# A change to a kernel

A Trainium2 kernel in raw Bass. Each change is traced through the code before it is run; then its result is given, and at the end why.

## The inputs

From the reference program:

~~~python
D_MODEL = 4096
BATCH = 1
SEQ = 256
DEPTH = 1
HGRN_HEADS = 16
HGRN_KEY_DIM = 128
HGRN_VAL_DIM = 128
HGRN_KEY_WIDTH = HGRN_HEADS * HGRN_KEY_DIM
HGRN_VAL_WIDTH = HGRN_HEADS * HGRN_VAL_DIM
CHUNK = 64
CONV_WIDTH = 2048
CONV_GROUPS = 16
CONV_K = 3
SPLIT_SIZES = (
    HGRN_KEY_WIDTH,
    HGRN_KEY_WIDTH,
    HGRN_VAL_WIDTH,
    HGRN_VAL_WIDTH,
    CONV_WIDTH,
    CONV_WIDTH,
    CONV_WIDTH,
    CONV_WIDTH,
    D_MODEL,
    D_MODEL,
)
IN_COLS = sum(SPLIT_SIZES)
EPS = 1e-6
kernel_name = "hgrn2_shortconv_gated_hybrid"
_drawn_inputs = setup_inputs
def setup_inputs(seed: int = 0) -> dict:
    key = jax.random.key(seed)
    ks = jax.random.split(key, 12)
    f32 = jnp.float32
    x = jax.random.normal(ks[0], (BATCH, SEQ, D_MODEL), f32)
    norm_w = 1.0 + 0.02 * jax.random.normal(ks[1], (DEPTH, D_MODEL), f32)
    w_in = jax.random.normal(ks[2], (DEPTH, D_MODEL, IN_COLS), f32) * D_MODEL ** -0.5
    lb_logits = 0.5 * jax.random.normal(ks[3], (DEPTH + 1, HGRN_KEY_WIDTH), f32)
    hgrn_norm_w = 1.0 + 0.02 * jax.random.normal(ks[4], (DEPTH, HGRN_VAL_DIM), f32)
    conv_w = jax.random.normal(ks[5], (DEPTH, CONV_K, CONV_WIDTH), f32) * CONV_K ** -0.5
    w_branch_a = jax.random.normal(ks[6], (DEPTH, HGRN_VAL_WIDTH, D_MODEL), f32) * HGRN_VAL_WIDTH ** -0.5
    w_branch_b = jax.random.normal(ks[7], (DEPTH, CONV_WIDTH, D_MODEL), f32) * CONV_WIDTH ** -0.5
    gate_bias = 0.01 * jax.random.normal(ks[8], (DEPTH, 2, D_MODEL), f32)
    w_out = jax.random.normal(ks[9], (DEPTH, D_MODEL, D_MODEL), f32) * D_MODEL ** -0.5
    final_norm_w = 1.0 + 0.02 * jax.random.normal(ks[10], (D_MODEL,), f32)
    return {"x": x, "norm_w": norm_w, "w_in": w_in, "lb_logits": lb_logits,
            "hgrn_norm_w": hgrn_norm_w, "conv_w": conv_w, "w_branch_a": w_branch_a,
            "w_branch_b": w_branch_b, "gate_bias": gate_bias, "w_out": w_out,
            "final_norm_w": final_norm_w}
def setup_inputs(seed=0):
    import zlib
    import numpy as np
    out = dict(_drawn_inputs(seed))
    spreads = {}
    factors = {'norm_w': 3.142, 'hgrn_norm_w': 64.0, 'gate_bias': 25.331, 'final_norm_w': 8.137}
    for name, (base, spread) in spreads.items():
        noise = np.random.default_rng([zlib.crc32(name.encode()), seed]).standard_normal(out[name].shape)
        drawn = base * np.exp(spread * noise) if base else spread * noise
        out[name] = __import__('jax').numpy.asarray(drawn.astype(out[name].dtype))
    for name, factor in factors.items():
        out[name] = (out[name] * factor).astype(out[name].dtype)
    return out
~~~

## The kernel

This version passes the check below. Parts that the changes do not touch are left out, as marked.

~~~python
import concourse.bass as bass
from concourse import mybir
from contextlib import ExitStack
F32 = mybir.dt.float32
F32R = mybir.dt.float32r
U32 = mybir.dt.uint32
ALU = mybir.AluOpType
ACT = mybir.ActivationFunctionType
AX = mybir.AxisListType
P = 128
T = 256
D = 4096
KT = D // P
BW = 2048
KB = BW // P
GW = 256
OW = 512
KC = 2
RING = 4
CD, CB = KT // KC, KB // KC
NP = BW // GW
NM = D // OW
# ... lines 23 to 30 left out
BLOCK_QF, BLOCK_VG, BLOCK_CH, BLOCK_BG = slice(0, 2), slice(2, 4), slice(5, 7), slice(4, 8, 3)
# ... lines 32 to 34 left out
BRANCH = 2 * CD
MERGE = 2 * CD + 2 * CB
CONV_CHUNK = NP * BRANCH
MERGE_CHUNK = 2 * CONV_CHUNK
OUT_CHUNK = MERGE_CHUNK + NM * MERGE
CONV_GROUP = 2 * NP
MERGE_GROUP = 2 * CONV_GROUP
OUT_GROUP = MERGE_GROUP + 4 * NM
KH = KT // 2
N_SEVEN = 7
O_SEVEN = 6
M_BYTES = 33 * 1024
QRING = 11
# ... lines 48 to 51 left out
        self.units = []
        for kind in kinds:
# ... lines 54 to 56 left out
        self.first = [sum(sizes[:u]) for u in range(len(sizes))]
        self.blocks = sum(sizes)
        self.sevens = sevens
        self.last_seven = kinds.rindex("S")
    def last_block(self, slots):
        return max(m for m in range(self.blocks) if m % QRING in slots)
GATES = Plan("NNSNSNSNSNSNSNSN")
OUTPUT = Plan("NNNSNSNSNSNSNSNN")
TURNS = (0, 4, 1, 5, 2, 6, 3, 7)
# ... lines 66 to 71 stand in the diff
XR_COUNT = (96, 48, 192, 144, 240)
AHEAD_UNITS = 2
NORM_TILES = 4
NORM_AT = {4 + 3 * n: n for n in range(8)}
def build(nc, x, norm_w, w_in, lb_logits, hgrn_norm_w, conv_w, w_branch_a, w_branch_b,
          gate_bias, w_out, final_norm_w, out):
    ctx = ExitStack()
    with ctx:
        def sb(name, shape, dt=F32):
            return ctx.enter_context(nc.sbuf_tensor(name, shape, dt))
        def at(name, shape, offset, dt=F32):
            return nc.alloc_sbuf_tensor_at(name, shape, dt, offset=offset)
        def sem(name):
            return ctx.enter_context(nc.semaphore(name))
        base = (nc.sbuf_base + PERIOD - 1) // PERIOD * PERIOD
        region_u = base
        region_y = region_u + KT * 2 * T * 4
# ... lines 89 to 91 left out
        region_g = region_m + M_BYTES
        region_t = region_g + 2 * 2 * OW * 4
        region_end = region_t + 2 * (T + 2) * 4
        ctx.enter_context(nc.sbuf_tensor("arena", [P, (region_end - nc.sbuf_base + 3) // 4], F32))
# ... lines 96 to 105 left out
        QF = at("QF", [P, QRING, 2 * OW], region_w)
        RP = [at(f"RP{i}", [P, 4, OW], region_r + 2 * i * KC * OW * 4) for i in range(2)]
        WS = [QS[:, KC * i:KC * i + KC, :] for i in range(RING)]
        RAW = [RP[i // 2][:, i % 2 * KC:(i % 2 + 1) * KC, :] for i in range(RING)]
# ... lines 110 to 123 left out
        W2 = 2 * T
# ... lines 125 to 130 left out
        QR = at("QR", [P, 2, T], scr + 16 * T)
        AD = at("AD", [P, 4, P], scr + 24 * T)
        AO = at("AO", [P, 2, P], scr + 32 * T)
# ... lines 134 to 140 stand in the diff
        IDN = sb("IDN", [P, P])
        NW = sb("NW", [P, KT])
# ... lines 143 to 152 left out
        PS = [ctx.enter_context(nc.psum_tensor(f"PS{i}", [P, 2, OW], F32)) for i in range(2)]
        QL = ctx.enter_context(nc.psum_tensor("QL", [P, 4, 512], F32))
# ... lines 155 to 159 left out
        raw_loaded = [sem(f"raw_loaded{i}") for i in range(RING)]
        hi_ready = sem("hi_ready")
        lo_ready = sem("lo_ready")
        w_used = sem("w_used")
        drained = sem("drained")
# ... lines 165 to 187 left out
        v_ready = sem("v_ready")
        t_sum = sem("t_sum")
        t_hi = sem("t_hi")
        t_ready = sem("t_ready")
        block_used = sem("block_used")
        conv_read = sem("conv_read")
# ... lines 194 to 199 stand in the diff
        h_done = sem("h_done")
        fq_turned = sem("fq_turned")
# ... lines 202 to 204 left out
        conv_turned = sem("conv_turned")
# ... lines 206 to 212 left out
        y_ready = sem("y_ready")
# ... lines 214 to 231 left out
            return ST[:, 12 + b:13 + b]
        def pair(t):
# ... lines 234 to 239 stand in the diff
            return [(first, head, 0)] + ([(0, count - head, head)] if count > head else [])
        block = ctx.enter_context(nc.Block())
        @block.sync
        def _(sp):
            sp.dma_start(VEC0[:, :], norm_w.rearrange("a (k p) -> (a k) p", p=P)).then_inc(gain_loaded, 16)
# ... lines 245 to 249 left out
            def load_pair(blocks, i, c, chunk, free=True):
                s = c % RING
                src = w_in[0][rows(c), 0:8 * BW].rearrange("(k p) (g c) -> p k g c", p=P, c=BW)
                src = src[:, :, blocks, bass.ds((i + 1) * GW - GW, GW)]
                if free:
                    sp.wait_ge(lo_ready, chunk - (RING - 1))
                dst = RAW[s][:, :, :].rearrange("p k (g c) -> p k g c", g=2)
                for k in range(KC):
                    sp.dma_start(dst[:, k, :, :], src[:, k, :, :]).then_inc(raw_loaded[s], 16)
            def load_wide(w, col, c, chunk):
                s = c % RING
                sp.wait_ge(lo_ready, chunk - (RING - 1))
                src = w[rows(c), bass.ds(col, OW)]
# ... lines 263 to 267 left out
            def branch(i, kinds, chunk0, first=False):
                for n, blocks in enumerate(kinds):
                    for c in range(CD):
                        if first and n == 0:
                            if c in X_WITH:
                                load_x(X_WITH[c])
                            if c == CD - 1:
                                load_vectors()
                        load_pair(blocks, i, c, chunk0 + BRANCH * i + n * CD + c,
                                  free=not (first and n == 0 and c < RING))
# ... lines 278 to 285 stand in the diff
                sp.wait_ge(lo_ready, chunk - (RING - 1))
                sp.dma_start(RAW[s][:, :, :], src[:, :, bass.ds((i + 1) * OW - OW, OW)]).then_inc(raw_loaded[s], 16 * KC)
# ... lines 288 to 293 stand in the diff
                        sp.wait_ge(merged, i)
                        sp.dma_start(M_DRAM[bass.ds(i + 1 - 2, 1)].rearrange("o p b c -> p (o b) c"), GA[:, :, :]).then_inc(spilled, 16)
                    if u == 9:
                        if first:
                            sp.wait_ge(y_ready, 2 * NP)
# ... lines 299 to 318 left out
            def load_output(k, col, c, chunk):
                s = c % RING
                sp.wait_ge(lo_ready, chunk - (RING - 1))
                src = w_out[0][k * P:(k + 1) * P, col:col + 2 * OW].rearrange("p (g c) -> p g c", c=OW)
# ... lines 323 to 354 left out
        def _(pool):
# ... lines 356 to 364 left out
            for n, m in enumerate(LEVELS[:6]):
                v = MASK[:, n * 64:(n + 1) * 64].rearrange("p (j r) -> p j r", r=m)
                pool.affine_select(out=v, in_=v, compare_op=ALU.is_ge, fill=0.0, base=0,
                                   pattern=[[-2 * m, 64 // m], [0, m]], channel_multiplier=1).then_inc(consts, 1)
# ... lines 369 to 374 stand in the diff
            act.activation(ST[:, 19:20], EPT[:, :], ACT.Sqrt)
            def hi(chunk, s, free=True):
                act.wait_ge(raw_loaded[s], (chunk - s) * (16 * KC // RING) + 16 * KC)
                if free:
                    act.wait_ge(w_used, chunk - (RING - 1))
                act.activation(WS[s][:, :, 0:OW], RAW[s][:, :, :], ACT.Copy).then_inc(hi_ready, 1)
# ... lines 381 to 404 left out
            def gates(i):
                for h in range(2):
                    one = bass.ds(i * 2 + h, 1)
                    act.activation(PRE[:, h * T:(h + 1) * T], SF[:, h * T:(h + 1) * T], ACT.Identity,
                                   scale=OMLB[:, one], bias=LB[:, one])
                act.drain()
                act.activation(K[:, :], PRE[:, :], ACT.Copy, scale=-1.0, bias=1.0).then_inc(gate_f, 1)
# ... lines 412 to 419 left out
            def branch(i, chunk0, a=None, first=False, is_conv=False, norm=False, scaled=False, last=False):
                for slot in range(SLOTS):
# ... lines 422 to 453 left out
                    if is_conv and slot == 15:
                        act.wait_ge(w_used, chunk0 + BRANCH * i + 2 * CD)
                        act.wait_ge(drained, CONV_GROUP + 2 * i + 1)
# ... lines 457 to 459 left out
            branch(0, 0, first=True)
            with act.Fori(1, NP) as i:
# ... lines 462 to 474 stand in the diff
                    act.wait_ge(raw_loaded[t], (chunk - s) * (16 * KC // RING) + 16 * KC)
                block_free(used, n + 2)
                for q, count, done in runs(n, 3):
                    op = act.activation(QS[:, q:q + count, 0:OW], RP[s // 2][:, 1 + done:1 + done + count, :], ACT.Copy)
                op.then_inc(hi_ready, 2)
                for m in range(2):
                    act.wait_ge(t_sum, sums + (2 * n_th + m + 1))
# ... lines 482 to 487 stand in the diff
                act.wait_ge(raw_loaded[s], (chunk - s) * (16 * KC // RING) + 16 * KC)
                block_free(used, n + 1)
# ... lines 490 to 502 stand in the diff
                            plain(plan, chunk0, used, u, h)
            def next_hi(plan, chunk0, used, c):
                n = plan.last_block((2 * c, 2 * c + 1))
                if n < plan.blocks - 1:
                    act.wait_ge(block_used, used + (n + 1))
# ... lines 508 to 521 stand in the diff
                        act.wait_ge(drained, group + 2)
                        act.activation(GA[:, :, :], GA[:, :, :], ACT.Sigmoid).then_inc(merge_gate, 1)
                        act.activation(GB[:, :, :], GB[:, :, :], ACT.Sigmoid).then_inc(merge_gate, 1)
# ... lines 525 to 528 left out
            def turned_hi(n):
                act.wait_ge(m_turned, n + 1)
                if n in (0, 2):
                    first, count = HALF_PAIRS[n // 2]
# ... lines 533 to 538 left out
            def output_hi(half):
                first, count = HALF_PAIRS[half]
# ... lines 541 to 553 left out
                                       accum_out=SSQ[:, b, n + g:n + g + 1]).then_inc(h_sq, 1)
            n_s = 0
# ... lines 556 to 563 stand in the diff
                        turned_hi(NM - 1)
                    n_th = 0
                    for u, (unit, _) in enumerate(OUTPUT.units):
# ... lines 567 to 581 left out
                    held = (p, n, (GA, GB))
                    n_s += 1
                else:
# ... lines 585 to 589 left out
                    held = (p, n, (GA,))
# ... lines 591 to 601 left out
        def _(dve):
            def after():
                dve.drain()
# ... lines 605 to 617 left out
            def lo(chunk, s):
                dve.wait_ge(hi_ready, chunk + 1)
                dve.tensor_tensor(WS[s][:, :, OW:2 * OW], RAW[s][:, :, :], WS[s][:, :, 0:OW],
                                  ALU.subtract).then_inc(lo_ready, 1)
# ... lines 622 to 780 left out
            def attention(a, slot):
# ... lines 782 to 803 left out
                if slot == 14:
                    dve.wait_ge(o_turned, a + 1)
                    ys = Y[:, bass.ds(a * 2, 2), :]
                    dve.tensor_scalar(O[:, :], SS[:, :], HW0, None, ALU.mult)
                    after()
# ... lines 809 to 824 stand in the diff
                            acc = CK[:, t, :]
                            if j == 0:
                                dve.tensor_scalar(acc, UP[:, t, j:T + j], tap, None, ALU.mult)
                            else:
                                dve.scalar_tensor_tensor(acc, UP[:, t, j:T + j], tap, acc, ALU.mult, ALU.add)
# ... lines 830 to 836 stand in the diff
                    dve.tensor_tensor(ys[:, :, T:2 * T], CK[:, :, :], ys[:, :, 0:T], ALU.subtract).then_inc(y_ready, 1)
                    after()
# ... lines 839 to 842 left out
            def branch(i, chunk0, a=None, first=False, is_conv=False, conv_of=None, norm=False, unscaled=False, last=False):
                for slot in range(SLOTS):
# ... lines 845 to 860 left out
                    if first and slot == 10:
                        lower_bounds()
# ... lines 863 to 869 stand in the diff
                    if conv_of is not None and 2 <= slot < 5:
                        convolve(conv_of, slot - 2, SC[1], SC[0])
                    if slot == 7:
                        after()
                        dve.wait_ge(w_used, chunk0 + BRANCH * i + CD)
# ... lines 875 to 895 left out
                    if slot == 15:
# ... lines 897 to 907 left out
                        else:
                            scaled(VG, PS[1]).then_inc(drained, 1)
                        after()
            branch(0, 0, first=True)
            with dve.Fori(1, NP) as i:
# ... lines 913 to 938 stand in the diff
                                           QS[:, q:q + count, 0:OW], ALU.subtract)
                op.then_inc(lo_ready, 2)
                for m in range(2):
                    dve.wait_ge(t_hi, sums_at + (2 * n_th + m + 1))
# ... lines 943 to 946 left out
            def plain(plan, chunk0, u, h):
                c = 2 * u + h
                chunk, n, s = chunk0 + c, plan.first[u] + 2 * h, c % RING
                dve.wait_ge(hi_ready, chunk + 1)
                for q, count, done in runs(n, 2):
# ... lines 952 to 963 stand in the diff
                dve.tensor_tensor(TMP[:, :], c, GB[:, 0, :], ALU.add)
                after()
                dve.tensor_tensor(GB[:, 1, :], d, TMP[:, :], ALU.add).then_inc(drained, 1)
# ... lines 967 to 981 left out
            def merge(i, first=False, last=False):
                chunk = MERGE_CHUNK + MERGE * i
                n_th = 0
                for u, (kind, _) in enumerate(GATES.units):
# ... lines 986 to 998 stand in the diff
                    if c == 2:
                        gates_late(i)
# ... lines 1001 to 1027 left out
            def finish_scale(p, n, tiles):
                after()
                for g, tile in enumerate(tiles):
                    cols = slice((n + g) * OW, (n + g + 1) * OW)
                    fw = FW[p % 2][:, g * OW:(g + 1) * OW].unsqueeze(1).broadcast_to([P, 2, OW])
                    op = dve.tensor_tensor(H[:, :, cols], tile[:, :, :], fw, ALU.mult)
                op.then_inc(h_done, 1)
# ... lines 1035 to 1041 stand in the diff
                dve.tensor_tensor(GA[:, 0, :], e, TMP[:, :], ALU.subtract)
                after()
# ... lines 1044 to 1050 stand in the diff
                after()
            n_s = 0
            n_sq = 0
# ... lines 1054 to 1061 stand in the diff
                            continue
                        if unit == "S":
# ... lines 1064 to 1081 left out
                    held = (p, n, (GA, GB))
                    n_s += 1
                    n_sq += 4
                else:
# ... lines 1086 to 1098 left out
                    held = (p, n, (GA,))
# ... lines 1100 to 1124 left out
        def _(pe):
# ... lines 1126 to 1193 left out
            def turn_conv(a, factor, u):
                pe.wait_ge(drained, CONV_GROUP + 2 * a + 2)
                blocks = [(h, b) for h in range(2) for b in range(2)]
                for g, (h, b) in enumerate(blocks):
                    pe.transpose(factor[:, g * P:(g + 1) * P], CF[:, b, h * P:(h + 1) * P], IDN[:, :])
                turn(u, [CSG[:, b, h * P:(h + 1) * P] for h, b in blocks], conv_turned)
# ... lines 1200 to 1223 left out
            def branch(i, chunk0, group0, a=None, first=False, is_conv=False, conv_of=None, norm=False):
                def between(c):
                    if a is not None:
                        attention(a, c)
                    if first and c == CD + 1:
                        turn_vectors()
                    if not is_conv and c == FQ_AT:
                        turn_fq(i, first)
                    if conv_of is not None and c == CONV_AT:
                        turn_conv(conv_of, SC[1], SC[0])
                    if norm and c == CONV_AT:
                        pe.wait_ge(rms_ready, 1)
                        pe.matmul(OB[:, 0:T], ONES[:, :], DG[:, :], start=True, stop=True).then_inc(rms_spread, 1)
                for n in range(2):
                    group(chunk0 + BRANCH * i, n * CD, CD, U, 0, n, group0 + 2 * i + n, between,
                          free=not first, x_first=first and n == 0, normed=norm and n == 1)
            branch(0, 0, 0, first=True)
            with pe.Fori(1, NP) as i:
# ... lines 1242 to 1249 stand in the diff
                pe.matmul(bank, top, w[:, OW:2 * OW], start=False, stop=False)
                return pe.matmul(bank, low, w[:, 0:OW], start=False, stop=stop)
            def halves_of(k, b):
# ... lines 1253 to 1259 stand in the diff
                for m in range(4):
# ... lines 1261 to 1268 stand in the diff
                    if final and m == 1:
                        op.then_inc(front_done, 1)
                    elif final and m == 3:
                        op.then_inc(w_used, 2 * CD)
                    elif final and m == 2:
                        op.then_inc(block_used, 3)
                    elif first and m == 2:
                        op.then_inc(block_used, 3)
                    elif not by_columns or m == 3:
                        op.then_inc(block_used, 1)
            def seven(plan, chunk0, sums, u, j, n_th, s1):
                chunk, n = chunk0 + 2 * u, plan.first[u]
                start, stop = n_th == 0, n_th == plan.sevens - 1
                pe.wait_ge(lo_ready, chunk + 2)
                three(PS[0][:, 0, :], *halves_of(j, 0), n, start, stop).then_inc(block_used, 1)
                three(QL[:, 0, :], *summed(2, j), n + 1, False, False).then_inc(block_used, 1)
                three(QL[:, 2, :], *halves_of(KH + j, 0), n + 2, False, False).then_inc(block_used, 1)
                pe.wait_ge(t_ready, sums + (2 * n_th + 1))
                three(PS[1][:, 1, :], *s1, n + 3, start, stop).then_inc(block_used, 1)
                three(PS[1][:, 0, :], *summed(1, j), n + 4, start, stop).then_inc(block_used, 1)
# ... lines 1289 to 1311 stand in the diff
                        n = TURN_AT[c - 2 * CD]
                        if n < NM - 1:
                            if n == 0:
                                pe.wait_ge(drained, MERGE_GROUP + 4 * i + 2)
                            if n in (2, 4):
                                pe.wait_ge(m_ready, n)
                                pe.wait_ge(v_sums, 1 + n // 2)
                            if n == NM - 2:
                                pe.wait_ge(drained, OUT_GROUP - 1)
                            pe.wait_ge(m_back[n % 3], n // 3 * 16 + 16)
                            turn_merged(n, MB[n % 3], turn_banks(n))
                gates(i, first)
                chunk0, g = MERGE_CHUNK + MERGE * i, MERGE_GROUP + 4 * i
# ... lines 1325 to 1331 left out
            n_s = 0
            for p, (kind, _, at_chunk, group_at) in enumerate(OUT_PARTS[:-1]):
                chunk = OUT_CHUNK + at_chunk
                if n_s == 2:
                    pe.wait_ge(half_drained, n_s)
                else:
                    pe.wait_ge(drained, OUT_GROUP + group_at - 1)
                if kind == "P":
                    for c in range(CD):
# ... lines 1341 to 1347 stand in the diff
                        pe.wait_ge(m_ready, max(NM - 2, TURNS.index(j // 4) + 1, TURNS.index((j + KH) // 4) + 1))
                    if unit == "S":
                        if n_th == 0:
                            pe.wait_ge(v_ready, 3)
                            pe.wait_ge(drained, OUT_GROUP + group_at)
                            if p == 0:
                                pe.wait_ge(m_ready, NM)
# ... lines 1355 to 1361 stand in the diff
                        turn_merged(NM - 1, GA, turn_banks(NM - 1))
                n_s += 1
            chunk0 = OUT_CHUNK + CD * (NM - 1)
            pe.wait_ge(drained, OUT_GROUP + NM - 2)
# ... lines 1366 to 1391 left out
~~~

## The check

Each version is built for the chip and then run in the instruction-level simulator with its race detector on. The run must end, and the outputs must be finite and agree with the reference within bounds. A version can fail by a data race, a semaphore race, a deadlock, NaN or inf, wrong values, a read of memory that it has not written, or a refusal by the build. The simulator fills memory that was never written with NaN and refuses most reads of bytes that still belong to an earlier tile. The race detector takes semaphore waits and drains, with what follows from them, as order. Queue order serves between TensorE's matmuls and transposes, except in the row-tile case below; on another engine it does not order a compute instruction's write after an earlier compute instruction's read, whatever the distance. It also counts as data races, when nothing orders them, two engines on one PSUM bank and 32-partition quadrant, reads included; two matmuls from different row tiles of one tiling mode into one bank and quadrant; and two Pool instructions in which different Q7 cores both read or both write the same 16 partitions, the cores being counted from each operand's start partition. A wait on an engine's compute instruction covers its earlier compute instructions. Most reads of SBUF or PSUM bytes last written under another tensor's name are refused, padding included.

## Change 1, to the kernel above

~~~diff
--- before.py
+++ after.py
@@ -66,6 +66,8 @@
 TURN_AT = {3: 0, 5: 1, 8: 2, 10: 3, 13: 4, 14: 5, 15: 6}
 HALF_PAIRS = ((0, 4), (4, 2))
 GATE_BLOCKS = GATES.blocks - 1
+FIRST_SEVEN = 3
+CONVS = NP - FIRST_SEVEN
 OUT_BLOCKS = OUTPUT.blocks - 1
 OUT_PARTS = (("S", 0, 0, 0), ("P", 2, 32, 2), ("S", 3, 48, 3), ("S", 5, 80, 5), ("P", 7, 112, 7))
 X_PLACES = ((11, 15, 19, 23, 27, 31), (6, 11, 16, 21, 26, 31))
@@ -134,7 +136,10 @@
         O = at("O", [P, W2], scr + 36 * T)
         O2 = at("O2", [P, W2], scr + 44 * T)
         GA, GB = [at(n, [P, 2, OW], region_g + i * 2 * OW * 4) for i, n in enumerate(("GA", "GB"))]
-        CF, CSG, CSF, CK = [at(n, [P, 2, T], region_g + 4 * W2 * i) for i, n in enumerate(("CF", "CSG", "CSF", "CK"))]
+        CF, CSF = GA[:, :, 0:T], GA[:, :, T:2 * T]
+        CSG, CK = GB[:, :, 0:T], GB[:, :, T:2 * T]
+        TX = at("TX", [P, 2, OW], region_y + (2 * KB - 2) * 2 * T * 4)
+        SIG = TX[:, 0, :].rearrange("p (b c) -> p b c", b=2)
         UP = at("UP", [P, 2, T + 2], region_t)
         TMP = at("TMP", [P, OW], region_t)
         MASK = sb("MASK", [P, 6 * 64])
@@ -194,6 +199,10 @@
         spilled = sem("spilled")
         m_back = [sem(f"m_back{i}") for i in range(3)]
         a_out = sem("a_out")
+        front_out = sem("front_out")
+        back_out = sem("back_out")
+        front_summed = sem("front_summed")
+        gate_sig = sem("gate_sig")
         front_done = sem("front_done")
         half_drained = sem("half_drained")
         h_ready = sem("h_ready")
@@ -234,6 +243,10 @@
             return t[:, :].rearrange("p (t n) -> p t n", t=2)
         def turn_banks(n):
             return (PS[0][:, 0, :], PS[0][:, 1, :]) if n >= NM - 2 else [QL[:, 2 * (n % 2) + j, :] for j in range(2)]
+        def used_at(product):
+            return GATE_BLOCKS * product
+        def sums_at(product):
+            return 2 * N_SEVEN * product
         def runs(first, count):
             first %= QRING
             head = min(count, QRING - first)
@@ -278,8 +291,29 @@
             branch(0, (BLOCK_QF, BLOCK_VG), 0, first=True)
             with sp.Fori(1, NP) as i:
                 branch(i, (BLOCK_QF, BLOCK_VG), 0)
-            with sp.Fori(0, NP) as i:
+            with sp.Fori(0, FIRST_SEVEN) as i:
                 branch(i, (BLOCK_BG, BLOCK_CH), CONV_CHUNK)
+            def load_conv(i, k, c, chunk):
+                s = c % RING
+                src = w_in[0][k * P:(k + 1) * P, 0:8 * BW].rearrange("p (g c) -> p g c", c=BW)
+                sp.wait_ge(lo_ready, chunk - (RING - 1))
+                for g, blocks in enumerate((BLOCK_BG, BLOCK_CH)):
+                    dst = RAW[s][:, g, :].rearrange("p (a c) -> p a c", a=2)
+                    sp.dma_start(dst, src[:, blocks, bass.ds((i + 1) * GW - GW, GW)]).then_inc(raw_loaded[s], 16)
+            def conv_seven(i, first=False):
+                chunk, sums = CONV_CHUNK + BRANCH * i, sums_at(i - FIRST_SEVEN)
+                n_th = 0
+                for u, (kind, j) in enumerate(GATES.units):
+                    if u == 0 and not first:
+                        sp.wait_ge(t_sum, sums)
+                    if u >= 2 and GATES.units[u - 2][0] == "S":
+                        n_th += 1
+                        sp.wait_ge(t_sum, sums + 2 * n_th)
+                    for h in range(2):
+                        load_conv(i, j + KH * h, 2 * u + h, chunk + 2 * u + h)
+            conv_seven(FIRST_SEVEN, first=True)
+            with sp.Fori(FIRST_SEVEN + 1, NP) as i:
+                conv_seven(i)
             def load_gates(i, k, c, chunk):
                 s = c % RING
                 src = w_in[0][k * P:(k + 1) * P, G_A:G_A + 2 * D].rearrange("p (g c) -> p g c", c=D)
@@ -288,6 +322,8 @@
             def merge(i, first=False, last=False):
                 chunk = MERGE_CHUNK + MERGE * i
                 for u, (_, j) in enumerate(GATES.units):
+                    if first and u == 0:
+                        sp.wait_ge(t_sum, sums_at(CONVS))
                     for h in range(2):
                         load_gates(i, j + KH * h, 2 * u + h, chunk + 2 * u + h)
                     if u == 5 and not first:
@@ -369,6 +405,30 @@
                 pool.wait_ge(consts, 7 + 2 * n)
                 pool.affine_select(out=v, in_=v, compare_op=ALU.is_ge, fill=0.0, base=m - 1,
                                    pattern=[[2 * m, 64 // m], [0, m]], channel_multiplier=-1).then_inc(consts, 1)
+            def weight_sums(i, u, n_th):
+                chunk, n = CONV_CHUNK + BRANCH * i + 2 * u, GATES.first[u]
+                s = 2 * u % RING
+                w12, w11, w22, w21 = [RP[s // 2][:, q, :] for q in range(4)]
+                sums = [QF[:, (n + 3 + q) % QRING, OW:2 * OW] for q in range(4)]
+                for t in (s, s + 1):
+                    pool.wait_ge(raw_loaded[t], (chunk - s) * (16 * KC // RING) + 16 * KC)
+                for q, (x, y) in enumerate(((w11, w12), (w22, w12), (sums[0], w22), (sums[2], w21))):
+                    pool.wait_ge(block_used, used_at(i - FIRST_SEVEN) + (n + 3 + q - QRING + 1))
+                    op = pool.tensor_tensor(sums[q], x, y, ALU.add)
+                    if q == 1 or q == 3:
+                        op.then_inc(t_sum, 1)
+                    if q in (1, 2):
+                        pool.drain()
+            def conv_seven(i):
+                n_th = 0
+                for u, (kind, _) in enumerate(GATES.units):
+                    if kind == "S":
+                        weight_sums(i, u, n_th)
+                        n_th += 1
+            pool.wait_ge(v_ready, 1)
+            conv_seven(FIRST_SEVEN)
+            with pool.Fori(FIRST_SEVEN + 1, NP) as i:
+                conv_seven(i)
         @block.scalar
         def _(act):
             act.wait_ge(consts, EPS_WRITTEN)
@@ -462,13 +522,11 @@
                 branch(i, 0, a=i - 1)
             branch(0, CONV_CHUNK, a=NP - 1, is_conv=True, scaled=True)
             branch(1, CONV_CHUNK, is_conv=True, norm=True)
-            with act.Fori(2, NP - 1) as i:
-                branch(i, CONV_CHUNK, is_conv=True)
-            branch(NP - 1, CONV_CHUNK, is_conv=True, last=True)
+            branch(2, CONV_CHUNK, is_conv=True, last=True)
             def block_free(used, n):
                 if n >= QRING:
                     act.wait_ge(block_used, used + (n - QRING + 1))
-            def seven(plan, chunk0, used, sums, u, n_th):
+            def seven(plan, chunk0, used, sums, u, n_th, conv_of=None):
                 chunk, n = chunk0 + 2 * u, plan.first[u]
                 s = 2 * u % RING
                 for t in (s, s + 1):
@@ -482,6 +540,10 @@
                     for q, count, _ in runs(n + 3 + 2 * m, 2):
                         op = act.activation(QS[:, q:q + count, 0:OW], QF[:, q:q + count, OW:2 * OW], ACT.Copy)
                     op.then_inc(t_hi, 1)
+                    if conv_of is not None and m == 0:
+                        act.wait_ge(conv_turned, conv_of + 1)
+                        act.activation(CSF[:, :, :], pair(PS[0][:, 0, :]), ACT.Copy)
+                        act.activation(UP[:, :, 2:T + 2], pair(PS[0][:, 1, :]), ACT.Copy).then_inc(conv_read, 1)
             def plain(plan, chunk0, used, u, h):
                 c = 2 * u + h
                 chunk, n, s = chunk0 + c, plan.first[u] + 2 * h, c % RING
@@ -490,13 +552,13 @@
                 for q, count, done in runs(n, 2):
                     op = act.activation(QS[:, q:q + count, 0:OW], RAW[s][:, done:done + count, :], ACT.Copy)
                 op.then_inc(hi_ready, 1)
-            def product_hi(plan, chunk0, used, sums):
+            def product_hi(plan, chunk0, used, sums, conv_of=None):
                 n_th = 0
                 for u, (kind, _) in enumerate(plan.units):
                     if u < AHEAD_UNITS:
                         continue
                     if kind == "S":
-                        seven(plan, chunk0, used, sums, u, n_th)
+                        seven(plan, chunk0, used, sums, u, n_th, conv_of if n_th == 0 else None)
                         n_th += 1
                     else:
                         for h in range(2):
@@ -508,14 +570,33 @@
                     hi(chunk0 + 2 * CD + c, c, free=False)
                 else:
                     hi(chunk0 + 2 * CD + c, c)
+            def conv_seven(i):
+                chunk, used = CONV_CHUNK + BRANCH * i, used_at(i - FIRST_SEVEN)
+                product_hi(GATES, chunk, used, sums_at(i - FIRST_SEVEN), conv_of=i - 1)
+                act.wait_ge(block_used, used + (GATES.first[GATES.last_seven] + 6))
+                act.wait_ge(y_ready, i + NP)
+                act.activation(TX[:, 1, :], PS[0][:, 0, :], ACT.Copy).then_inc(a_out, 1)
+                for c in range(RING):
+                    if c == 2:
+                        act.wait_ge(front_done, i + (1 - FIRST_SEVEN))
+                        act.activation(GA[:, :, :], QL[:, 0:2, :], ACT.Copy).then_inc(front_out, 1)
+                    if c == 3:
+                        act.wait_ge(w_used, chunk + 2 * CD)
+                        act.activation(GB[:, :, :], QL[:, 2:4, :], ACT.Copy).then_inc(back_out, 1)
+                    next_hi(GATES, chunk, used, c)
+                act.wait_ge(front_summed, i + (1 - FIRST_SEVEN))
+                act.activation(SIG, CSF[:, :, :], ACT.Sigmoid).then_inc(gate_sig, 1)
+            act.wait_ge(v_ready, 1)
+            conv_seven(FIRST_SEVEN)
+            with act.Fori(FIRST_SEVEN + 1, NP) as i:
+                conv_seven(i)
             def merge(i, first=False, last=False):
                 chunk = MERGE_CHUNK + MERGE * i
                 group = MERGE_GROUP + 4 * i
-                act.wait_ge(v_ready, 1)
-                product_hi(GATES, chunk, GATE_BLOCKS * i, 2 * N_SEVEN * i)
+                product_hi(GATES, chunk, used_at(i + CONVS), sums_at(i + CONVS), conv_of=NP - 1 if first else None)
                 for c in range(2 * CB + RING):
                     if c < RING:
-                        next_hi(GATES, chunk, GATE_BLOCKS * i, c)
+                        next_hi(GATES, chunk, used_at(i + CONVS), c)
                     else:
                         hi(chunk + 2 * CD + c, c % RING)
                     if c == RING:
@@ -556,8 +637,8 @@
             for p, (kind, n, at_chunk, _) in enumerate(OUT_PARTS):
                 chunk = OUT_CHUNK + at_chunk
                 if kind == "S":
-                    used = GATE_BLOCKS * NM + OUT_BLOCKS * n_s
-                    sums = 2 * N_SEVEN * NM + 2 * O_SEVEN * n_s
+                    used = used_at(NM + CONVS) + OUT_BLOCKS * n_s
+                    sums = sums_at(NM + CONVS) + 2 * O_SEVEN * n_s
                     if p == 0:
                         for h in range(2):
                             plain(OUTPUT, chunk, used, AHEAD_UNITS, h)
@@ -809,16 +890,15 @@
                     dve.tensor_copy(ys[:, :, 0:T], pair(O))
                     after()
                     dve.tensor_tensor(ys[:, :, T:2 * T], pair(O), ys[:, :, 0:T], ALU.subtract).then_inc(y_ready, 1)
-            def convolve(a, step, factor, u, held=False):
+            def convolve(a, step, factor=None, u=None):
                 if step == 0:
                     dve.wait_ge(conv_turned, a + 1)
                     dve.memset(UP[:, :, 0:2], 0.0)
-                    op = dve.tensor_copy(UP[:, :, 2:T + 2], pair(u))
-                    if held:
-                        op = dve.tensor_copy(CSF[:, :, :], pair(factor))
-                    op.then_inc(conv_read, 1)
+                    dve.tensor_copy(UP[:, :, 2:T + 2], pair(u)).then_inc(conv_read, 1)
                     after()
                 if step == 1:
+                    if u is None:
+                        dve.wait_ge(conv_read, a + 1)
                     for j in range(3):
                         for t in range(2):
                             tap = VT2[:, bass.ds(a * 2 + (16 * j + t), 1)]
@@ -830,7 +910,7 @@
                         after()
                 if step == 2:
                     ys = Y[:, bass.ds(a * 2 + KB, 2), :]
-                    dve.tensor_tensor(CK[:, :, :], CK[:, :, :], CSF[:, :, :] if held else pair(factor), ALU.mult)
+                    dve.tensor_tensor(CK[:, :, :], CK[:, :, :], CSF[:, :, :] if factor is None else pair(factor), ALU.mult)
                     after()
                     dve.tensor_copy(ys[:, :, 0:T], CK[:, :, :])
                     after()
@@ -863,7 +943,7 @@
                     if a is not None:
                         attention(a, slot)
                     if last and slot == 10:
-                        dve.wait_ge(w_used, MERGE_CHUNK - CD + (N_SEVEN + 1) // KC)
+                        dve.wait_ge(w_used, CONV_CHUNK + BRANCH * FIRST_SEVEN - CD + (N_SEVEN + 1) // KC)
                         seven_sums(N_SEVEN, XT)
                     if last and slot == 12:
                         seven_lo(0, N_SEVEN, XT, U[:, 0:N_SEVEN, P:T], U[:, 0:N_SEVEN, T + P:2 * T])
@@ -913,26 +993,25 @@
                 branch(i, 0, a=i - 1)
             branch(0, CONV_CHUNK, a=NP - 1, is_conv=True)
             branch(1, CONV_CHUNK, is_conv=True, conv_of=0, norm=True)
-            with dve.Fori(2, NP - 1) as i:
-                branch(i, CONV_CHUNK, is_conv=True, conv_of=i - 1, unscaled=True)
-            branch(NP - 1, CONV_CHUNK, is_conv=True, conv_of=NP - 2, unscaled=True, last=True)
-            def seven(plan, chunk0, used, sums_at, u, n_th):
+            branch(2, CONV_CHUNK, is_conv=True, conv_of=1, unscaled=True, last=True)
+            def seven(plan, chunk0, used, sums_at, u, n_th, given=False):
                 chunk, n = chunk0 + 2 * u, plan.first[u]
                 s = 2 * u % RING
-                w12, w11, w22, w21 = [RP[s // 2][:, q, :] for q in range(4)]
-                sums = [QF[:, (n + 3 + q) % QRING, OW:2 * OW] for q in range(4)]
-                for t in (s, s + 1):
-                    dve.wait_ge(raw_loaded[t], (chunk - s) * (16 * KC // RING) + 16 * KC)
-                if n + 6 >= QRING:
-                    dve.wait_ge(block_used, used + (n + 6 - QRING + 1))
-                for q, count, done in runs(n + 3, 2):
-                    op = dve.tensor_tensor(QF[:, q:q + count, OW:2 * OW], RP[s // 2][:, 1 + done:1 + done + count, :],
-                                           w12.unsqueeze(1).broadcast_to([P, count, OW]), ALU.add)
-                op.then_inc(t_sum, 1)
-                after()
-                dve.tensor_tensor(sums[2], sums[0], w22, ALU.add)
-                after()
-                dve.tensor_tensor(sums[3], sums[2], w21, ALU.add).then_inc(t_sum, 1)
+                if not given:
+                    w12, w11, w22, w21 = [RP[s // 2][:, q, :] for q in range(4)]
+                    sums = [QF[:, (n + 3 + q) % QRING, OW:2 * OW] for q in range(4)]
+                    for t in (s, s + 1):
+                        dve.wait_ge(raw_loaded[t], (chunk - s) * (16 * KC // RING) + 16 * KC)
+                    if n + 6 >= QRING:
+                        dve.wait_ge(block_used, used + (n + 6 - QRING + 1))
+                    for q, count, done in runs(n + 3, 2):
+                        op = dve.tensor_tensor(QF[:, q:q + count, OW:2 * OW], RP[s // 2][:, 1 + done:1 + done + count, :],
+                                               w12.unsqueeze(1).broadcast_to([P, count, OW]), ALU.add)
+                    op.then_inc(t_sum, 1)
+                    after()
+                    dve.tensor_tensor(sums[2], sums[0], w22, ALU.add)
+                    after()
+                    dve.tensor_tensor(sums[3], sums[2], w21, ALU.add).then_inc(t_sum, 1)
                 dve.wait_ge(hi_ready, chunk + 2)
                 for q, count, done in runs(n, 3):
                     op = dve.tensor_tensor(QS[:, q:q + count, OW:2 * OW], RP[s // 2][:, 1 + done:1 + done + count, :],
@@ -952,12 +1031,54 @@
                     op = dve.tensor_tensor(QS[:, q:q + count, OW:2 * OW], RAW[s][:, done:done + count, :],
                                            QS[:, q:q + count, 0:OW], ALU.subtract)
                 op.then_inc(lo_ready, 1)
+            def conv_seven(i):
+                chunk, used, sums = CONV_CHUNK + BRANCH * i, used_at(i - FIRST_SEVEN), sums_at(i - FIRST_SEVEN)
+                n_th = 0
+                for u, (kind, _) in enumerate(GATES.units):
+                    if u < AHEAD_UNITS:
+                        continue
+                    if kind == "S":
+                        seven(GATES, chunk, used, sums, u, n_th, given=True)
+                        n_th += 1
+                    else:
+                        for h in range(2):
+                            plain(GATES, chunk, u, h)
+                    if u in (3, 5):
+                        convolve(i - 1, (u - 1) // 2)
+                a, c, d, e = PS[0][:, 0, :], PS[0][:, 1, :], PS[1][:, 0, :], PS[1][:, 1, :]
+                dve.wait_ge(a_out, i + (1 - FIRST_SEVEN))
+                dve.tensor_tensor(TX[:, 0, :], c, TX[:, 1, :], ALU.add)
+                after()
+                dve.tensor_tensor(TX[:, 1, :], d, TX[:, 0, :], ALU.add)
+                for n in range(2):
+                    lo(chunk + 2 * CD + n, n)
+                dve.wait_ge(front_out, i + (1 - FIRST_SEVEN))
+                dve.tensor_tensor(GA[:, :, :], GA[:, :, :], TX[:, :, :], ALU.subtract)
+                after()
+                for b in range(2):
+                    op = dve.tensor_tensor(GA[:, b, :], e, GA[:, b, :], ALU.add)
+                op.then_inc(front_summed, 1)
+                lo(chunk + 2 * CD + 2, 2)
+                dve.wait_ge(back_out, i + (1 - FIRST_SEVEN))
+                dve.tensor_tensor(GB[:, 0, :], a, GB[:, 0, :], ALU.add)
+                dve.tensor_tensor(GB[:, 1, :], GB[:, 1, :], TX[:, 1, :], ALU.add).then_inc(drained, 1)
+                after()
+                lo(chunk + 2 * CD + 3, 3)
+                dve.tensor_tensor(CSG[:, :, :], CSG[:, :, :], CK[:, :, :], ALU.mult)
+                dve.tensor_tensor(CF[:, :, :], CF[:, :, :], CSF[:, :, :], ALU.mult)
+                dve.wait_ge(gate_sig, i + (1 - FIRST_SEVEN))
+                after()
+                dve.tensor_tensor(CF[:, :, :], CF[:, :, :], SIG, ALU.mult).then_inc(drained, 1)
+                after()
+            conv_seven(FIRST_SEVEN)
+            with dve.Fori(FIRST_SEVEN + 1, NP) as i:
+                conv_seven(i)
             def gates_early(i):
                 a, c, d, e = PS[0][:, 0, :], PS[0][:, 1, :], PS[1][:, 0, :], PS[1][:, 1, :]
                 dve.wait_ge(bias_loaded, 32 * i + 32)
                 dve.tensor_tensor(GA[:, 0, :], GA[:, 0, :], GB[:, 0, :], ALU.add)
                 after()
-                dve.wait_ge(block_used, GATE_BLOCKS * i + (GATES.first[GATES.last_seven] + 6))
+                dve.wait_ge(block_used, used_at(i + CONVS) + (GATES.first[GATES.last_seven] + 6))
                 dve.tensor_tensor(GB[:, 0, :], a, GB[:, 0, :], ALU.add)
                 dve.tensor_tensor(GA[:, 0, :], e, GA[:, 0, :], ALU.add)
                 after()
@@ -986,13 +1107,13 @@
                     if u < AHEAD_UNITS:
                         continue
                     if kind == "S":
-                        seven(GATES, chunk, GATE_BLOCKS * i, 2 * N_SEVEN * i, u, n_th)
+                        seven(GATES, chunk, used_at(i + CONVS), sums_at(i + CONVS), u, n_th)
                         n_th += 1
                     else:
                         for h in range(2):
                             plain(GATES, chunk, u, h)
-                    if first and 2 <= u < 5:
-                        convolve(NP - 1, u - 2, PS[0][:, 0, :], PS[0][:, 1, :], held=True)
+                    if first and u in (3, 5):
+                        convolve(NP - 1, (u - 1) // 2)
                 for c in range(2 * CB + RING):
                     if c == 0:
                         gates_early(i)
@@ -1035,7 +1156,7 @@
                 after()
             def output_early(p, n_s):
                 c, d, e = PS[0][:, 1, :], PS[1][:, 0, :], PS[1][:, 1, :]
-                dve.wait_ge(a_out, n_s + 1)
+                dve.wait_ge(a_out, CONVS + n_s + 1)
                 dve.tensor_tensor(TMP[:, :], c, GB[:, 0, :], ALU.add)
                 after()
                 dve.tensor_tensor(GB[:, 1, :], d, TMP[:, :], ALU.add)
@@ -1044,7 +1165,7 @@
                 dve.tensor_tensor(GA[:, 1, :], e, GB[:, 1, :], ALU.subtract).then_inc(drained, 1)
                 after()
             def output_late(chunk, n_s):
-                dve.wait_ge(front_done, NM + n_s + 1)
+                dve.wait_ge(front_done, CONVS + NM + n_s + 1)
                 dve.tensor_tensor(GA[:, :, :], QL[:, 0:2, :], GA[:, :, :], ALU.add).then_inc(half_drained, 1)
                 dve.wait_ge(w_used, chunk + 2 * CD)
                 dve.tensor_tensor(GB[:, :, :], QL[:, 2:4, :], GB[:, :, :], ALU.add).then_inc(drained, 1)
@@ -1054,8 +1175,8 @@
             for p, (kind, n, at_chunk, _) in enumerate(OUT_PARTS):
                 chunk = OUT_CHUNK + at_chunk
                 if kind == "S":
-                    used = GATE_BLOCKS * NM + OUT_BLOCKS * n_s
-                    sums = 2 * N_SEVEN * NM + 2 * O_SEVEN * n_s
+                    used = used_at(NM + CONVS) + OUT_BLOCKS * n_s
+                    sums = sums_at(NM + CONVS) + 2 * O_SEVEN * n_s
                     n_th = 0
                     for u, (unit, _) in enumerate(OUTPUT.units):
                         if u < AHEAD_UNITS:
@@ -1242,8 +1363,7 @@
                 branch(i, 0, 0, a=i - 1)
             branch(0, CONV_CHUNK, CONV_GROUP, a=NP - 1, is_conv=True)
             branch(1, CONV_CHUNK, CONV_GROUP, is_conv=True, conv_of=0, norm=True)
-            with pe.Fori(2, NP) as i:
-                branch(i, CONV_CHUNK, CONV_GROUP, is_conv=True, conv_of=i - 1)
+            branch(2, CONV_CHUNK, CONV_GROUP, is_conv=True, conv_of=1)
             def three(bank, top, low, q, start, stop):
                 w = QS[:, q % QRING, :]
                 pe.matmul(bank, top, w[:, 0:OW], start=start, stop=False)
@@ -1253,7 +1373,7 @@
                 return U[:, k, b * P:(b + 1) * P], U[:, k, T + b * P:T + (b + 1) * P]
             def summed(n, j):
                 return SV[:, n, j, 0:P], SV[:, n, j, P:2 * P]
-            def plain(plan, chunk0, u, j, back_drained=None):
+            def plain(plan, chunk0, u, j, front=None, back=None, between=None):
                 chunk, n = chunk0 + 2 * u, plan.first[u]
                 first, final = u == 0, u == len(plan.units) - 1
                 by_columns = first or final
@@ -1261,8 +1381,12 @@
                     g, h = (m // 2, m % 2) if by_columns else (m % 2, m // 2)
                     if m in (0, 1 if by_columns else 2):
                         pe.wait_ge(lo_ready, chunk + h + 1)
-                    if first and m == 2 and back_drained is not None:
-                        pe.wait_ge(drained, back_drained)
+                    if m == 0 and front is not None:
+                        pe.wait_ge(*front)
+                    if m == 2 and back is not None:
+                        pe.wait_ge(*back)
+                    if m == 2 and between is not None:
+                        between()
                     for b in range(2):
                         op = three(QL[:, 2 * g + b, :], *halves_of(j + KH * h, b), n + 2 * h + g,
                                    first and h == 0, final and h == 1)
@@ -1289,23 +1413,35 @@
                 pe.wait_ge(t_ready, sums + (2 * n_th + 2))
                 three(PS[0][:, 1, :], *summed(0, j), n + 5, start, stop).then_inc(block_used, 1)
                 three(QL[:, 3, :], *halves_of(KH + j, 1), n + 6, False, False).then_inc(block_used, 1)
-            def gates(i, first):
-                pe.wait_ge(v_ready, 1)
-                pe.wait_ge(y_ready, 2 * NP - 1)
-                pe.wait_ge(drained, MERGE_GROUP + 4 * i - 2)
+            def product_of(chunk0, sums, front, back, conv_of, sevens_ready):
                 n_th = 0
                 for u, (kind, j) in enumerate(GATES.units):
                     if kind == "S":
                         if n_th == 0:
-                            pe.wait_ge(drained, MERGE_GROUP + 4 * i)
-                            if first:
-                                pe.wait_ge(conv_read, NP)
-                        seven(GATES, MERGE_CHUNK + MERGE * i, 2 * N_SEVEN * i, u, j, n_th, halves_of(j, 1))
+                            pe.wait_ge(*sevens_ready)
+                        seven(GATES, chunk0, sums, u, j, n_th, halves_of(j, 1))
                         n_th += 1
+                    elif u == 0:
+                        plain(GATES, chunk0, u, j, front, back)
+                    elif u == 1 and conv_of is not None:
+                        plain(GATES, chunk0, u, j, between=lambda: turn_conv(conv_of, PS[0][:, 0, :], PS[0][:, 1, :]))
                     else:
-                        plain(GATES, MERGE_CHUNK + MERGE * i, u, j)
-                    if first and u == 0:
-                        turn_conv(NP - 1, PS[0][:, 0, :], PS[0][:, 1, :])
+                        plain(GATES, chunk0, u, j)
+            def conv_seven(i, first=False):
+                n = i - FIRST_SEVEN
+                front, back = ((y_ready, NP + FIRST_SEVEN - 1), None) if first else ((front_out, n), (back_out, n))
+                product_of(CONV_CHUNK + BRANCH * i, sums_at(n), front, back, i - 1, (conv_read, i))
+            pe.wait_ge(v_ready, 1)
+            conv_seven(FIRST_SEVEN, first=True)
+            with pe.Fori(FIRST_SEVEN + 1, NP) as i:
+                conv_seven(i)
+            def gates(i, first):
+                chunk0, sums = MERGE_CHUNK + MERGE * i, sums_at(i + CONVS)
+                if first:
+                    product_of(chunk0, sums, (front_out, CONVS), (back_out, CONVS), NP - 1, (conv_read, NP))
+                else:
+                    pe.wait_ge(drained, MERGE_GROUP + 4 * i - 2)
+                    product_of(chunk0, sums, None, None, None, (drained, MERGE_GROUP + 4 * i))
             def merge(i, first=False, last=False):
                 def between(c):
                     if last and c - 2 * CD in TURN_AT:
@@ -1341,7 +1477,7 @@
                         pe.wait_ge(lo_ready, chunk + c + 1)
                         product(0, c % RING, U, c * KC, KT).then_inc(w_used, 1)
                     continue
-                sums = 2 * N_SEVEN * NM + 2 * O_SEVEN * n_s
+                sums = sums_at(NM + CONVS) + 2 * O_SEVEN * n_s
                 n_th = 0
                 for u, (unit, j) in enumerate(OUTPUT.units):
                     if p == 0:
@@ -1355,7 +1491,7 @@
                         seven(OUTPUT, chunk, sums, u, j, n_th, (OX[:, j, 0:P], OX[:, j, P:2 * P]))
                         n_th += 1
                     else:
-                        plain(OUTPUT, chunk, u, j, OUT_GROUP + group_at if n_s == 2 else None)
+                        plain(OUTPUT, chunk, u, j, back=(drained, OUT_GROUP + group_at) if n_s == 2 and u == 0 else None)
                     if p == 0 and u == 0:
                         pe.wait_ge(merged, NM)
                         pe.wait_ge(m_ready, NM - 1)
~~~

### Trace

1. Hunks in order.
   - Constants: FIRST_SEVEN=3, CONVS=5.
   - Buffers: CF/CSF become halves of GA, CSG/CK halves of GB; TX and SIG lie on Y rows 30-31.
   - Semaphores front_out, back_out, front_summed, gate_sig; helpers used_at, sums_at.
   - SP: `load_conv`, `conv_seven`, with t_sum waits before RAW slots are reloaded.
   - Pool: `weight_sums` writes QF[..., OW:2*OW] and increments t_sum.
   - ACT: conv copies into CSF/UP, a_out/front_out/back_out copies, SIG.
   - DVE: convolve without step 0, `seven(given=True)`, recombination, shifted counts.
   - PE: conv branches 3..7 become products in QL/PS; `plain` takes front/back/between.

2. Counts. GATES has 9 N and 7 S units: 9*4+7*7=85 blocks. The first plain adds 3+1 to block_used, the final one 3 (its last block shows through w_used), so 84 per product = GATE_BLOCKS. The final unit adds 2*CD=32 to w_used = BRANCH. Five conv products give front_done 5 and t_sum 70=sums_at(5), which the merge and output waits add. Whether an omitted line still waits on an unshifted front_done cannot be seen.

3. SP. `load_conv` issues two DMAs of +16, 32 per chunk = 16*KC, so `(chunk - s) * 8 + 32` holds. Can a reload overwrite weights that Pool still reads? Unit 4 reuses unit 2's slots and waits t_sum sums+2. The last S, unit 14, is covered at the next product's u=0 by `sp.wait_ge(t_sum, sums)`; the merge has sums_at(5). RAW is closed.

4. PSUM. For conv 4, n=1: PE u=0 waits front_out 1 before QL[0:2] and back_out 1 before QL[2:4]; ACT increments them once per product after reading. `turn_conv` writes PS[0] after drained CONV_GROUP+2*3+2, past every DVE read of PS. Sevens wait conv_read 4, which ACT posts after reading PS[0]. At conv 3, conv_read is 2 from the branches plus ACT's 1. The last product hands front_out 5 to the merge. No bank conflict appears.

5. GA/GB reuse. ACT's GA copy overwrites CF and CSF: PE's transposes precede conv_turned, which ACT waited for, and the CSF read precedes `act.wait_ge(y_ready, i + NP)`. The GB copy is covered likewise. Step 0's memset is gone, but UP[:, :, 0:2] keeps the branch-2 zeros unless an omitted line writes TMP before the merge; the printed TMP writes come in gates and output code. SP's bias load in the first merge follows y_ready 16.

6. TX takes 2*512*4=4096 bytes, exactly Y rows 30-31. Convolve(7) writes Y there only after the last SIG read and `after()`, so PE later reads bytes written as Y. The algebra, GA0=QL0+e-(c+a), GA1=QL1+e-(d+c+a), GB0=QL2+a, GB1=QL3+d+c+a, agrees with the printed lines of output_early and output_late.

7. DVE writes `TX[:, 1, :], d, TX[:, 0, :]`, then two `lo` calls and a front_out wait, then reads TX in `GA - TX`, with no drain between. Does front_out follow from the TX write? ACT reaches it through front_done and hi of c=0,1; those need lo_ready values of chunk+29 and chunk+30, earlier than the TX write. Only two intervening DVE instructions separate write and read. The Trainium skill (VectorE page) says one intervening operation removed the stale read in measurement, yet treats a same-engine read-after-write as needing a semaphore. This one stays possible.

8. Pool's sums, conv 3, unit 2: n=8, slots 11..14 mod 11 = 0,1,2,3. Pool waits block_used 1,2,3,4, given by PE unit 0. q0 writes sums[0] in QF slot 0, columns OW:2*OW. q1 writes sums[1] with t_sum +1. After a drain, q2 computes `sums[0] + w22`, reading slot 0 again; q3 posts t_sum 2. Pool's own read-after-writes are closed by `if q in (1, 2): pool.drain()`.

9. Who may write slot 0 after t_sum 1? ACT waits `t_sum, sums + (2 * n_th + m + 1)` = 1, copies slots 0-1 from QF[..., OW:2*OW] into QS[..., 0:OW], and posts t_hi 1. DVE, in `seven`, waits `t_hi, sums_at + 1` for m=0. The lines just after are omitted, but the printed PE line fixes what must happen: PE waits t_ready 1 and runs `three(PS[1][:, 1, :], *s1, n + 3, ...)`, which uses `w[:, OW:2*OW]` of QS slot 0 as the low half. So the low part must replace the raw sum in those same bytes, from t_hi 1 and before t_ready 1.

10. Is that overwrite ordered after Pool's q2 read of sums[0]? The t_sum increment sits on q1 and covers q0 and q1 only. q2 and q3 are covered by t_sum 2, which ACT awaits for m=1, after t_hi 1 has already gone out. DVE's other waits in `seven` are hi_ready, independent of Pool's q2. Block_used and the drain hold Pool only. No wait therefore puts the DVE write after the q2 read.

11. Did the old form have this hazard? Formerly DVE issued sums[2] from sums[0], called `after()`, issued sums[3], and only then did the low parts, so the drain ordered it. `given=True` skips that block, and with it the drain that separated the read from the overwrite. Pool's q3 reads sums[2], which DVE overwrites only for m=1, after t_sum 2: closed. The hole is sums[0] alone, in each of seven units in five products.

12. Deadlock: ACT waits conv_turned inside unit 2; PE supplies it at u=1 from chunks prepared ahead, with drained from the previous conv. Pool's block_used needs only PE's earlier blocks. DVE's conv_read wait at u=3 follows ACT's unit 2. No cycle is visible.

13. Ranking. The cross-engine conflict on QF/QS slot (n+3)%11 (Pool q2 reading sums[0], DVE writing its low part after t_hi) is unordered by any semaphore on every schedule and is first met at conv 3, unit 2. The undrained TX read comes later and is less certain. Wrong values could follow when DVE wins, but the detector should report the unordered pair first. A data race is forecast.

Verdict before the run: it fails with a data race (chance of passing: 7 in 100).

### Result

The version failed with a data race.

~~~text
RaceCondition: Single-core race (core 0)
WRITE(QS_59) without proper synchronization with prior op READ(QF_60) which is Pool instruction #26, but this WRITE is only synchronized with Pool instructions through #25.
Prior Instruction I-2553 :  PL TensorTensor wait:S[block_used]>=3 out=[dt.float32@QF_60_set+2560:[[11264, 128], [1, 512]]] in=[dt.float32@QF_60_set+512:[[11264, 128], [1, 512]], dt.float32@RP0_61_set+1024:[[2048, 128], [1, 512]]] op=AluOpType.add 
Current Instruction I-6111 : DVE TensorTensor wait:S[t_hi]>=1 out=[dt.float32r@QS_59_set+512:[[11264, 128], [1024, 2], [1, 512]]] in=[dt.float32@QF_60_set+512:[[11264, 128], [1024, 2], [1, 512]], dt.float32r@QS_59_set:[[11264, 128], [1024, 2], [1, 512]]] op=AluOpType.subtract  update:S[t_ready]++1
~~~

## Trying a fix

Steps 9 to 11 found it: Pool's q2 reads sums[0], the message's I-2553 with `block_used`>=3, and DVE's I-6111 after `t_hi`>=1 overwrites it. The first `t_sum` increment, on q1 (#25), must move to q2 (#26); `weight_sums` serves all products.

~~~diff
--- before.py
+++ after.py
@@ -416,5 +416,5 @@
                     pool.wait_ge(block_used, used_at(i - FIRST_SEVEN) + (n + 3 + q - QRING + 1))
                     op = pool.tensor_tensor(sums[q], x, y, ALU.add)
-                    if q == 1 or q == 3:
+                    if q >= 2:
                         op.then_inc(t_sum, 1)
                     if q in (1, 2):
~~~

With the first increment on q2, t_sum, ACT's copy and t_hi carry q2's read ahead of DVE's write. The count stays two per unit. The added block_used dependence is n - 5, met by earlier units, so no deadlock should arise. q3 reads only sums[2], guarded by the second increment. The undrained TX read of step 7 and left-out aliases remain the risk. Chance of passing: 80 in 100.

The patched version failed with a data race.

~~~text
RaceCondition: Single-core race (core 0)
READ(TX_94) without proper synchronization with prior op WRITE(TX_94) which is DVE instruction #1005, but this READ is only synchronized with DVE instructions through #1004.
Prior Instruction I-6197 : DVE TensorTensor out=[dt.float32@TX_94_set+512:[[1024, 128], [1, 512]]] in=[dt.float32@PS1_set:[[1024, 128], [1, 512]], dt.float32@TX_94_set:[[1024, 128], [1, 512]]] op=AluOpType.add 
Current Instruction I-6203 : DVE TensorTensor wait:S[front_out]>=1 out=[dt.float32@GA_92_set:[[1024, 128], [1, 1024]]] in=[dt.float32@GA_92_set:[[1024, 128], [1, 1024]], dt.float32@TX_94_set:[[1024, 128], [1, 1024]]] op=AluOpType.subtract 
~~~

### A second try, on top of the first

The Pool race is gone and the next race, which step 7 left possible, now shows; the first cause stands. In DVE's `conv_seven`, `TX[:, 1, :]` is written from PS[1] and `TX[:, 0, :]`: this is I-6197, DVE #1005. The `after()` before it covers only through #1004, the write of `TX[:, 0, :]`. Two `lo` calls follow, then I-6203 reads both halves of TX in the GA subtraction. Its front_out wait cannot cover #1005: it comes through ACT from PE's front_done, which needs lo_ready of the final unit, posted before the TX write. The change's recombination lacks a drain there. One `after()` before the front_out wait supplies it and also precedes the later `TX[:, 1, :]` read for GB. The remaining printed reads of freshly written GA and CF in this recombination already follow a drain.

~~~diff
--- before.py
+++ after.py
@@ -1053,4 +1053,5 @@
                 for n in range(2):
                     lo(chunk + 2 * CD + n, n)
+                after()
                 dve.wait_ge(front_out, i + (1 - FIRST_SEVEN))
                 dve.tensor_tensor(GA[:, :, :], GA[:, :, :], TX[:, :, :], ALU.subtract)
~~~

The drain puts #1005 and both lo writes before the GA subtraction, in every conv product. It changes no semaphore count and no storage, and waits only for DVE's own earlier work, so it adds no cycle. The GB reads of TX and the SIG product are then drained or awaited. A third hidden fault, in an alias or a left-out line, is what remains. Chance of passing: 84 in 100.

The patched version passed the check.

The first run confirms the repair of the QF race; the pass confirms the two hunks together, and the drain was never run alone. The patched version, not run on a chip, cures both faults. ACT's copy of the first two sums gives up its overlap with q2, and DVE drains once more per conv product.

The first cause's "`weight_sums` serves all products" is false: it serves the five conv products; DVE forms the sums of the merges.

## Why change 1 failed

Two rules decide the runs. A semaphore covers work only through the instruction that increments it, so an increment on the producer of a sum does not cover a later reader; the first message shows this. Before the change the `after()` that followed DVE's `sums[2]` instruction kept that read ahead of the low parts, and `given=True` skips it.

The second rule is that a read of bytes which the same Vector engine has just written needs a drain or a wait that follows from the write. The second message shows that the check does not accept two intervening `lo` instructions as that order. The Trainium skill's VectorE page likewise says that AWS's compiler treats such a read as needing a semaphore.

On a chip. The first fault is exposed there too: the Trainium skill's overview calls unsynchronized concurrent access to one memory a real hazard, and if DVE wins, q2 adds a low part instead of the sum. That was not run.

The trace in hindsight. Steps 8 to 11 decided the first failure, step 10 with "covers q0 and q1 only". Step 9 inferred the omitted DVE write from PE's use of the slot; the message confirms it.

Step 7 is incomplete in "those need lo_ready values of chunk+29 and chunk+30". These are the values that SP waits for before it reloads the slots that the two hi calls read. `next_hi` also waits for `block_used` 79 and 81, both inside unit 14, whose products need chunk+30, and `front_done` comes in the final unit and needs chunk+32. None of these waits for the TX write, so the missing order stands.

The second suspect, the undrained TX read that step 7 left "possible", is a race of its own: with only the first one mended, the run failed on it. Step 13 ranked the two in the order in which the check met them.

To carry over. When a chain of sums moves to another engine and a later step overwrites an intermediate sum in place, check that the overwrite waits for the last reader of that sum, by a semaphore that this reader or a later compute instruction or drain of its engine raises, and not only for its producer. Then check each read of bytes that the same engine has just written for a drain or a wait that follows from the write; intervening instructions do not satisfy the check.
